# A change to a kernel

A Trainium2 kernel in raw Bass. Each change is traced through the code before it is run; then its result is given, and at the end why.

## The inputs

From the reference program:

~~~python
D_MODEL = 1024
BATCH = 1
SEQ = 256
DEPTH = 2
HEAD_DIM = 64
N_HEADS_A = 4
N_HEADS_B = 4
N_HEADS_C = 4
N_HEADS_D = 4
N_KV_D = 2
DIFF_DIM = HEAD_DIM // 2
IDX_HEADS = 8
IDX_DIM = 64
TOPK_MAX = 256
WINDOW = 128
BLOCK = 128
D_FF = 4 * D_MODEL
D_PLE = 256
ROPE_THETA = 10000.0
EPS = 1e-6
NEG_INF = -1e30
MIX_WIDTH = (N_HEADS_A + N_HEADS_B + N_HEADS_C + N_HEADS_D) * HEAD_DIM
SPLIT_WIDTHS = (
    N_HEADS_A * HEAD_DIM, N_HEADS_A * HEAD_DIM, N_HEADS_A * HEAD_DIM,
    IDX_HEADS * IDX_DIM, IDX_DIM, IDX_HEADS,
    N_HEADS_B * HEAD_DIM, N_HEADS_B * HEAD_DIM, N_HEADS_B * HEAD_DIM,
    N_HEADS_B,
    N_HEADS_C * HEAD_DIM, N_HEADS_C * HEAD_DIM, N_HEADS_C * HEAD_DIM,
    N_HEADS_D * HEAD_DIM, N_KV_D * HEAD_DIM, N_KV_D * HEAD_DIM,
)
D_IN = sum(SPLIT_WIDTHS)
ATTN_GROUPS = ((128, 1), (512, 4), (2048, 16))
N_GROUPS = len(ATTN_GROUPS)
HEADS_PER_GROUP = 6
N_ATTN_HEADS = N_GROUPS * HEADS_PER_GROUP
ATTN_WIDTH = N_ATTN_HEADS * HEAD_DIM
def setup_inputs(seed=0):
    out = dict(first_inputs(seed))
    for name, value in second_inputs(seed + 1).items():
        if name != "x":
            out[name + "_2"] = value
    return out
def setup_inputs(seed=0):
    import zlib
    import numpy as np
    out = dict(_drawn_inputs(seed))
    spreads = {}
    factors = {'lambda_q2': 5.467,
     'diff_subln': 2.851,
     'norm_pre_mlp': 2.765,
     'norm_post_mlp': 2.983,
     'rel_bias_2': 8.0,
     'b_in_2': 8.0,
     'sinks': 4.735}
    for name, (base, spread) in spreads.items():
        noise = np.random.default_rng([zlib.crc32(name.encode()), seed]).standard_normal(out[name].shape)
        drawn = base * np.exp(spread * noise) if base else spread * noise
        out[name] = __import__('jax').numpy.asarray(drawn.astype(out[name].dtype))
    for name, factor in factors.items():
        out[name] = (out[name] * factor).astype(out[name].dtype)
    return out
~~~

## The kernel

This version passes the check below. Parts that the changes do not touch are left out, as marked.

~~~python
import math
from contextlib import ExitStack
import numpy as np
import concourse.bass as bass
from concourse import mybir
F32 = mybir.dt.float32
F32R = mybir.dt.float32r
BF16 = mybir.dt.bfloat16
I32 = mybir.dt.int32
ALU = mybir.AluOpType
ACT = mybir.ActivationFunctionType
AX = mybir.AxisListType
P = 128
DM = 1024
S = 256
TILES = S // P
DEPTH = 2
KB = DM // P
COLS = 512
UK = 4
UNIT = UK * COLS
RAW = 4
PARTS = 2
HD = 64
EPS = 1e-6
LN_EPS = 1e-5
NEG = -1e30
# ... lines 28 to 30 left out
A_Q, A_K, A_V, A_IQ, A_IK, A_IW = 0, 256, 512, 768, 1280, 1344
B_Q, B_K, B_V, B_F = 1352, 1608, 1864, 2120
C_Q, C_K, C_V = 2124, 2380, 2636
D_Q, D_K, D_V = 2892, 3148, 3276
D_IN = 3404
# ... lines 36 to 41 left out
ATTN_W = 1152
HG = 6
GROUPS = ((128, 1), (512, 4), (2048, 16))
RQ0 = 3 * ATTN_W
SEG1 = 7
LAST2 = RQ0 - 6 * COLS
IN2 = 11648
RH, RDV = 4, 512
YA_W = 384
# ... lines 51 to 53 left out
V_RET, V_GATE, V_AP, V_RP, V_OUT, V_FFN, UNITS2 = 14, 30, 46, 48, 56, 60, 104
T_QK, T_JOB, T_MIX, T_N2, T_P, T_MLP, T_PX, TS1 = 4, 11, 30, 34, 38, 40, 56, 60
T2_QK, T2_JOB, T2_YA, T2_RET, T2_YB, T2_M, T2_FX, T2_FFN, TS2 = 4, 13, 31, 34, 42, 50, 54, 58, 80
# ... lines 57 to 70 stand in the diff
    if t <= T2_QK:
        return t
    return t - (T2_YA - T2_QK) - (0 if t <= T2_RET else T2_YB - T2_RET)
class Tally:
    def __init__(self, sem, per, credit=0, step=1):
        self.sem, self.per, self.credit, self.step = sem, per, credit, step
    def at(self, blk, layer, k):
        base = self.credit + (DEPTH * self.per[0] if blk else 0)
        return layer * (self.per[blk] * self.step) + (k + base) * self.step
def constants():
    i = np.arange(P)
    c = {}
    ident = np.eye(P, dtype=np.float32)
    tri = (np.arange(S)[:, None] <= np.arange(S)[None, :]).astype(np.float32)
# ... lines 85 to 91 stand in the diff
                             np.where(i[None] > i[:, None], 0.0, NEG)], 1).astype(np.float32)
# ... lines 93 to 100 left out
    c["c_rot"] = np.ascontiguousarray(np.stack([tile_rows(np.cos(ang)), tile_rows(np.sin(ang))], 1)).astype(np.float32)
# ... lines 102 to 109 left out
    ok = np.concatenate([np.tile((dist >= 0) & (d <= w) & (d % s == 0), (HG, 1)) for w, s in GROUPS])
    c["c_onehot"] = onehot
    c["c_ok"] = np.stack([ok.astype(np.float32), np.where(ok, 0.0, NEG).astype(np.float32)], 1)
    lam0 = np.array([0.8 - 0.6 * math.exp(-0.3 * n) for n in range(DEPTH)])
# ... lines 114 to 120 stand in the diff
        def psum(name, shape):
            return ctx.enter_context(nc.psum_tensor(name, shape, F32))
        def sem(name):
            return ctx.enter_context(nc.semaphore(name))
# ... lines 125 to 128 left out
        XH = sb("XH", [P, KB, S], F32R)
        XL = sb("XL", [P, KB, S], F32R)
        MH = sb("MH", [P, UK, S], F32R)
        ML = sb("ML", [P, UK, S], F32R)
        YH = sb("YH", [P, KB, S], F32R)
        YL = sb("YL", [P, KB, S], F32R)
        gains = sb("gains", [P, 2, DM])
        arena = sb("arena", [P, 17100])
        def room(lo, *dims):
            n = int(np.prod(dims))
            ap = arena[:, lo:lo + n]
            if len(dims) == 1:
                return ap
            names = "abcd"[:len(dims)]
            kw = {names[i]: dims[i] for i in range(1, len(dims))}
            return ap.rearrange(f"p ({' '.join(names)}) -> p {' '.join(names)}", **kw)
        Z = room(0, TILES, D_IN)
        DUP = room(6808, TILES, 384)
        QT = room(7576, 21, S)
        PR = room(12952, 2, 4, S)
        PT = room(15000, 2, TILES, 512)
# ... lines 150 to 156 left out
        TMP = room(2048, TILES, COLS)
# ... lines 158 to 173 stand in the diff
        TMP2 = room(12288, TILES, COLS)
        H2 = room(0, TILES, 256)
        swap = sb("swap", [P, 2, COLS])
        BIN = swap[:]
# ... lines 178 to 188 stand in the diff
        freq = sb("freq", [P, 96])
# ... lines 190 to 199 left out
        mx, nm, ls = (sb(n, [P, 12, 4]) for n in ("mx", "nm", "ls"))
        rl, es, ds_ = (sb(n, [P, 12, 4]) for n in ("rl", "es", "ds_"))
# ... lines 202 to 207 left out
        G = psum("G", [P, 4, 512])
        T = psum("T", [P, 2, 512])
        A = psum("A", [P, 2, 512])
# ... lines 211 to 214 left out
        s_used = Tally(sem("s_used"), (UNITS1, UNITS2), credit=PARTS)
        s_half = Tally(sem("s_half"), (2, 2))
        s_evac = Tally(sem("s_evac"), (CH1, 29), credit=2)
        s_t = Tally(sem("s_t"), (TS1, TS2))
        s_thi = Tally(sem("s_thi"), (TS1 - 26, TS2 - 35))
        s_tfree = Tally(sem("s_tfree"), (TS1, TS2), credit=2)
        s_x = Tally(sem("s_x"), (3, 2), credit=1)
# ... lines 222 to 237 left out
        s_log = Tally(sem("s_log"), (len(JOBS1), len(JOBS2)))
        s_nm = Tally(sem("s_nm"), (len(JOBS1), len(JOBS2)))
        s_exp = Tally(sem("s_exp"), (len(JOBS1), len(JOBS2)), credit=2)
        s_pv = Tally(sem("s_pv"), (len(JOBS1), len(JOBS2)))
        s_o = Tally(sem("s_o"), (len(JOBS1), len(JOBS2)), credit=2)
# ... lines 243 to 245 left out
        s_gain = Tally(sem("s_gain"), (2, 4), step=16)
        s_p = Tally(sem("s_p"), (1, 0), step=16)
        s_pp = Tally(sem("s_pp"), (2, 0), credit=2)
# ... lines 249 to 255 stand in the diff
        s_ro = Tally(sem("s_ro"), (0, RH))
# ... lines 257 to 263 left out
        s_const3 = sem("s_const3")
# ... lines 265 to 268 left out
        s_sin = sem("s_sin")
# ... lines 270 to 279 stand in the diff
                sp.wait_ge(s_lo.sem, s_lo.at(blk, L, u - RAW + 1))
                dst = raw[:, slot, 0:kb * cols].rearrange("p (k n) -> p k n", n=cols)
                return sp.dma_start(dst, src).then_inc(s_raw[slot].sem, 16)
# ... lines 283 to 285 left out
            def const(dst, src, sem_=s_const):
                sp.dma_start(dst, src).then_inc(sem_, 16)
# ... lines 288 to 335 left out
            with sp.Fori(0, DEPTH) as L:
# ... lines 337 to 349 left out
                    w_in_chunks(i, 0, 0, 0)
# ... lines 351 to 376 stand in the diff
# ... lines 377 to 419 left out
        def size(blk, c):
# ... lines 421 to 424 left out
            if c in (V_AP, V_AP + 1):
# ... lines 426 to 434 stand in the diff
# ... lines 435 to 445 left out
        def pair(n):
            return A[:, :, :] if n == 2 else G[:, 2 * n:2 * n + 2, :]
        @block.tensor
        def _(pe):
# ... lines 450 to 467 left out
            def bank_pair(n, cols=COLS):
                return lambda m: pair(n)[:, m, 0:cols]
            def chunk(blk, L, i, c, group, cols=COLS, hx=XH, lx=XL):
                for k in range(2):
                    unit(blk, L, i, c + k, hx, lx, UK * k, UK, cols, bank_pair(group, cols), k == 0, k == 1)
            def transposes(blk, L, i, t, blocks):
                pe.wait_ge(s_tfree.sem, s_tfree.at(blk, L, 2 * i + t - 1))
                for n, src in enumerate(blocks):
                    tr = nc.tensor.transpose(T[:, t % 2, n * P:(n + 1) * P], src, ident[:])
                tr.then_inc(s_t.sem, 1)
            def both(src, blocks):
                return [src[:, m, b * P:(b + 1) * P] for b in blocks for m in range(TILES)]
            def first_chunk(blk, L, c, t, xh, x, group=0):
                for k, (ready, n) in enumerate(((s_xh, xh), (s_x, x))):
                    pe.wait_ge(ready.sem, ready.at(blk, L, n))
                    turn(blk, L, 0, t + 2 * k, X[:, :, k * COLS:(k + 1) * COLS], UK)
                for k in range(2):
                    pe.wait_ge(s_tfree.sem, s_tfree.at(blk, L, t + 2 + 2 * k))
                    unit(blk, L, 0, c + k, XH, XL, UK * k, UK, COLS, bank_pair(group), k == 0, k == 1)
            def second_chunk(blk, L, c, between):
                unit(blk, L, 0, c, XH, XL, 0, UK, COLS, bank_pair(0), True, False)
                between()
                unit(blk, L, 0, c + 1, XH, XL, UK, UK, COLS, bank_pair(0), False, True)
            def turn(blk, L, i, t, src, nblocks, per=2):
                for b in range(0, nblocks, per):
                    transposes(blk, L, i, t + b // per, both(src, range(b, min(b + per, nblocks))))
            def job_outputs(blk, L, q, jobs, t0):
                kind, m, x = jobs[q]
                pe.wait_ge(s_tfree.sem, s_tfree.at(blk, L, t0 + job_end(jobs, q)))
# ... lines 497 to 521 stand in the diff
            pe.wait_ge(s_xin, 64)
            pe.wait_ge(s_bvec, 1)
            def logits1(L, q):
                kind, m, x = JOBS1[q]
# ... lines 526 to 529 left out
                if kind in "CD":
# ... lines 531 to 537 stand in the diff
                    dst = logit(q, u)
                    if kind == "C":
                        qb, kb = 13 + u // 2, 15 + u // 2
                        part = slice(32 * (2 * x + u % 2), 32 * (2 * x + u % 2) + 32)
# ... lines 542 to 555 left out
# ... lines 556 to 574 stand in the diff
                    if beside:
                        beside(q, False)
                    if q < len(jobs):
                        logits(L, q)
                    if beside:
                        beside(q, True)
                    if 1 <= q <= len(jobs):
                        job_turn(blk, L, q - 1, jobs, t0, probs)
                    if q >= 2:
                        job_outputs(blk, L, q - 2, jobs, t0)
# ... lines 585 to 680 left out
            with pe.Fori(0, DEPTH) as L:
                def w_in_chunk(i, c, u):
                    pe.wait_ge(s_evac.sem, s_evac.at(1, L, 2 * i + c - 1))
                    chunk(1, L, i, u, c % 2)
                first_chunk(1, L, 0, 0, 0, 0)
                with pe.Fori(0, 2) as i:
                    for c in range(1, 3):
# ... lines 688 to 703 stand in the diff
                            o = A[:, h % 2, 0:S] if kt == 0 else A[:, h % 2, S:S + P]
                            mm = nc.tensor.matmul(o, QTR[:, 8 + 2 * h + b, kt * P:(kt + 1) * P],
                                                  QTR[:, 2 * h + b, kt * P:S], start=b == 0, stop=b == 1)
                    mm.then_inc(s_sc.sem, 1)
                def outputs(h):
                    v = lambda kt: VR[:, kt, h * RDV:(h + 1) * RDV]
# ... lines 710 to 723 stand in the diff
# ... lines 724 to 782 left out
        def _(act):
            def act_(out_, in_, func, **kw):
                return nc.scalar.activation(out_, in_, func, **kw)
            def hi(blk, L, i, c):
                n, slot = size(blk, c), c % RAW
                act.wait_ge(s_raw[slot].sem, landed(blk, L, i, c))
                act.wait_ge(s_used.sem, s_used.at(blk, L, 4 * i + c - 1))
                act_(whi[:, c % PARTS, 0:n], raw[:, slot, 0:n], ACT.Copy).then_inc(s_hi.sem, 1)
            def his(blk, L, i, *cs):
                for c in cs:
                    hi(blk, L, i, c)
# ... lines 794 to 805 left out
            def turn_copy(blk, L, t, n, dst):
                for b in range(0, n, 2):
# ... lines 808 to 810 left out
                    act_(dst[:, b:b + k, :], T[:, tt % 2, 0:k * S].rearrange("p (k s) -> p k s", s=S),
                         ACT.Copy).then_inc(s_tfree.sem, 1)
            def root(blk, L, k, norm, n):
                act.wait_ge(s_ms.sem, s_ms.at(blk, L, k))
                act_(stat[:, 1, norm, 0:n], stat[:, 0, norm, 0:n], ACT.Sqrt).then_inc(s_sd.sem, 1)
            def exps(blk, L, q, jobs, probs):
# ... lines 817 to 840 stand in the diff
                const(subln, a["diff_subln"].rearrange("l n -> (l n)").partition_broadcast(P))
            act.sem_inc(s_exp.sem, s_exp.credit)
            act.wait_ge(s_tab, 1)
            act_(lsum, lsum, ACT.Exp).then_inc(s_le, 1)
# ... lines 845 to 847 left out
# ... lines 848 to 856 stand in the diff
                hi(0, L, 0, 0)
                turn_hi(0, L, 0, 2, UK, XH[:, UK:KB], gain=prec[:, 0, UK:KB])
                hi(0, L, 0, 1)
                act.wait_ge(s_x.sem, s_x.at(0, L, 0))
# ... lines 861 to 864 left out
                def project(i, c, cols=COLS):
                    act.wait_ge(s_used.sem, s_used.at(0, L, 4 * i + 2 * c + 2))
                    for m in range(TILES):
                        dst = Z[:, m, c * COLS:c * COLS + cols] if isinstance(i, int) else \
                            Z[:, m, bass.ds(i * 1024 + c * COLS, cols)]
                        src = pair(2 if c == CH1 - 1 else c % 2)[:, m, 0:cols]
                        ins = act_(dst, src, ACT.Copy, scale=stat[:, 2, 0, m:m + 1])
                    ins.then_inc(s_evac.sem, 1)
# ... lines 873 to 934 left out
                def inner(i, j, used, bank=0):
                    act.wait_ge(s_used.sem, s_used.at(0, L, 4 * i + used))
                    for m in range(TILES):
                        ins = act_(H[:, m, :], pair(bank)[:, m, :], ACT.Relu, scale=stat[:, 2, 3, m:m + 1])
# ... lines 939 to 945 stand in the diff
# ... lines 946 to 969 left out
            with act.Fori(0, DEPTH) as L:
# ... lines 971 to 974 left out
# ... lines 975 to 988 stand in the diff
                    act.wait_ge(s_evac.sem, s_evac.at(1, L, c + 1))
                    act_(dst, src, func).then_inc(s_sz.sem, 1)
# ... lines 991 to 1031 left out
                root(1, L, 6, 3, 2)
# ... lines 1033 to 1039 stand in the diff
                tt(lamv[:, n * 128:n * 128 + 64], lamv[:, n * 128:n * 128 + 64], lamv[:, n * 128 + 64:n * 128 + 128], ALU.mult)
            pool.drain()
            half = 16
# ... lines 1043 to 1068 left out
            with pool.Fori(0, DEPTH) as L:
# ... lines 1070 to 1077 left out
                ts(cur[:, 8:12], cur[:, 4:8], 1.0 / SCALE["D"], None, ALU.mult).then_inc(s_cur.sem, 1)
# ... lines 1079 to 1089 left out
                pool.wait_ge(s_evac.sem, s_evac.at(0, L, CH1))
                rope(pool, nc.gpsimd, RTP, D_K, 2, HD, 0)
                pool.drain()
                for kv in range(2):
                    for r in range(2):
# ... lines 1095 to 1100 stand in the diff
            def lo(blk, L, i, c):
                n, slot = size(blk, c), c % RAW
                dve.wait_ge(s_hi.sem, s_hi.at(blk, L, 4 * i + c + 1))
                tt(wlo[:, c % PARTS, 0:n], raw[:, slot, 0:n], whi[:, c % PARTS, 0:n].bitcast(F32),
                   ALU.subtract).then_inc(s_lo.sem, 1)
            def los(blk, L, i, *cs):
                for c in cs:
                    lo(blk, L, i, c)
# ... lines 1109 to 1129 left out
            def prep(blk, L, q, jobs):
# ... lines 1131 to 1141 stand in the diff
                if kind == "D":
# ... lines 1143 to 1145 left out
                if kind == "D":
# ... lines 1147 to 1155 stand in the diff
                    nc.vector.tensor_copy(dst[:, q % 2, kt, 0:w], T[:, t % 2, 0:w]).then_inc(s_tfree.sem, 1)
# ... lines 1157 to 1168 stand in the diff
                nc.vector.reciprocal(rl[:, q, :], ls[:, q, :])
                dve.drain()
                src = A[:, q % 2, 0:4 * HD].rearrange("p (u d) -> p u d", d=HD)
# ... lines 1172 to 1184 left out
            def run_jobs(blk, L, jobs, t0, dst, beside=None):
                for q in range(len(jobs) + 2):
                    if q < len(jobs):
                        prep(blk, L, q, jobs)
                    if 1 <= q <= len(jobs):
                        copy_turned(blk, L, q - 1, jobs, t0, dst)
                    if q >= 2:
                        outputs(blk, L, q - 2, jobs)
                    if beside:
                        beside(q)
# ... lines 1195 to 1211 left out
                stt(out=sind[:], in0=turns, scalar=-c, in1=sind[:], op0=ALU.mult, op1=ALU.add)
# ... lines 1213 to 1230 stand in the diff
            dve.drain()
            dve.sem_inc(s_xh.sem, 1)
            dve.sem_inc(s_x.sem, 1)
# ... lines 1234 to 1246 left out
            with dve.Fori(0, DEPTH) as L:
# ... lines 1248 to 1252 left out
                invert(0, L, 1, 0, 2).then_inc(s_rs.sem, 1)
# ... lines 1254 to 1260 stand in the diff
                for r in range(2):
# ... lines 1262 to 1306 left out
                    ts(LF[:, 4], LF[:, 3], -1.0 / SCALE["B"], None, ALU.mult).then_inc(s_lf.sem, 1)
# ... lines 1308 to 1318 left out
                def beside(q):
                    if q == 0:
                        lo(0, L, 0, 13)
                    elif q == 3:
                        dve.wait_ge(s_evac.sem, s_evac.at(0, L, CH1))
                        rope(dve, nc.vector, RT, D_Q, 4, HD, 0).then_inc(s_rope.sem, 1)
                    if q in (0, 1, 4, 5):
                        pick(1, TOPK // 4)
                    if q == 5:
                        mask(1)
                    elif q in (6, 7):
                        lo(0, L, 0, 8 + q)
# ... lines 1331 to 1405 left out
            with dve.Fori(0, DEPTH) as L:
                turn_lo(1, L, 0, 0, KB, XH, XL)
                los(1, L, 0, 0, 1)
# ... lines 1409 to 1433 stand in the diff
                    cos, sin = (rot[:, n].unsqueeze(2).to_broadcast([P, TILES, 2, P]) for n in range(2))
                    u = RTR[:]
                    tt(u[:, 0], x2, sin, ALU.mult)
                    tt(u[:, 1], x1, sin, ALU.mult)
                    dve.drain()
                    tt(x1, x1, cos, ALU.mult)
                    tt(x2, x2, cos, ALU.mult)
                    dve.drain()
# ... lines 1442 to 1459 stand in the diff
                        decayed(2 * (c - 12) + 1)
# ... lines 1461 to 1586 left out
~~~

## The check

Each version is built for the chip and then run in the instruction-level simulator with its race detector on. The run must end, and the outputs must be finite and agree with the reference within bounds. A version can fail by a data race, a semaphore race, a deadlock, NaN or inf, wrong values, a read of memory that it has not written, or a refusal by the build. The simulator fills memory that was never written with NaN and refuses most reads of bytes that still belong to an earlier tile.

## Change 1, to the kernel above

~~~diff
--- before.py
+++ after.py
@@ -57,14 +57,17 @@
 JOBS1 = [("B", 0, 0), ("A", 0, 0), ("B", 1, 0), ("C", 0, 0), ("C", 1, 0), ("C", 0, 1), ("C", 1, 1),
          ("A", 1, 0), ("D", 0, 0), ("D", 1, 0)]
 Q_TURN_C, Q_TURN_D = 1, 5
-JOBS2 = [("E", m, h) for h in range(HG) for m in range(TILES)]
+JOBS2 = [("E", m, pair) for pair in range(HG // 2) for m in range(TILES)]
+ATT_UNITS = 8
 MIXCOL = {"A": 0, "B": 256, "C": 512, "D": 768}
 SCALE = {"A": HD ** -0.5, "B": HD ** -0.5, "C": (HD // 2) ** -0.5, "D": HD ** -0.5, "E": HD ** -0.5}
 def job_banks(jobs, q):
-    between = 2 * (q >= Q_TURN_C) + 2 * (q >= Q_TURN_D) if jobs is JOBS1 else 0
+    if jobs is JOBS2:
+        return sum(2 * (m + 1) for _, m, _ in jobs[:q])
+    between = 2 * (q >= Q_TURN_C) + 2 * (q >= Q_TURN_D)
     return sum(m + 1 for _, m, _ in jobs[:q]) + between
 def job_end(jobs, q):
-    return job_banks(jobs, q) + jobs[q][1] + 1
+    return job_banks(jobs, q) + (2 if jobs is JOBS2 else 1) * (jobs[q][1] + 1)
 def split_no(blk, t):
     if blk == 0:
         return t if t <= T_QK else t - (T_MIX - T_QK)
@@ -85,7 +88,6 @@
     causal = np.where(np.arange(S)[None, :] <= np.arange(S)[:, None], 0.0, NEG).astype(np.float32)
     tile_rows = lambda a: np.ascontiguousarray(a.reshape(TILES, P, -1).transpose(1, 0, 2))
     c["c_ident"] = ident
-    c["c_flip"] = np.ascontiguousarray(ident[::-1])
     c["c_tri"] = tile_rows(tri)
     c["c_causal"] = tile_rows(causal)
     c["c_masks"] = np.stack([np.where(i[None] <= i[:, None], 0.0, NEG),
@@ -114,7 +116,7 @@
     c["c_lam"] = np.concatenate([lam0, 1.0 - lam0]).astype(np.float32)
     return c
 def program(nc, a, out):
-    bias_rows = nc.dram_tensor("bias_rows", (2, 18, 512), F32R, kind="Internal").ap()
+    bias_rows = nc.dram_tensor("bias_rows", (18, P, 512), F32, kind="Internal").ap()
     with ExitStack() as ctx:
         def sb(name, shape, dt=F32):
             return ctx.enter_context(nc.sbuf_tensor(name, shape, dt))
@@ -158,16 +160,18 @@
         PP = room(4096, TILES, DM)
         SG = room(8192, TILES, COLS)
         PB = room(14400, TILES, D_PLE)
-        Z2 = room(0, TILES, RQ0)
+        ZQK = room(0, TILES, 2 * ATTN_W)
+        ZV = room(4608, TILES, ATTN_W)
         QT2 = room(6912, 18, S)
-        PR2 = room(11520, 2, 3, S)
-        PT2 = room(13056, 2, TILES, 384)
+        PR2 = room(11520, 2, 3, P), room(12288, 2, 3, S)
+        PT2 = room(13824, 2, 1, 384), room(14592, 2, TILES, 384)
+        YA = room(16128, TILES, YA_W)
         BR = YH, YL
         QK = room(0, TILES, 2048)
         VR = room(4096, TILES, 2048)
         QTR = room(8192, 16, S)
         SCT = room(12288, RH, 384)
-        RTR = room(13056, 2, TILES, 2, P)
+        RTR = gains[:].rearrange("p a b -> p (a b)")[:, 0:1024].rearrange("p (a m h d) -> p a m h d", a=2, m=TILES, h=2)
         GZ = room(8192, TILES, COLS)
         SZ = room(9216, TILES, COLS)
         M = room(10240, TILES, DM)
@@ -178,11 +182,12 @@
         tri = swap[:, 0].rearrange("p (m s) -> p m s", m=TILES)
         causal = swap[:, 1].rearrange("p (m s) -> p m s", m=TILES)
         ident = sb("ident", [P, P])
-        flip = sb("flip", [P, P], F32R)
         identb = sb("identb", [P, P], BF16)
         maskb = sb("maskb", [P, 2, P], BF16)
         amask = sb("amask", [P, TILES, S], BF16)
         decay = sb("decay", [P, RH, 2, P])
+        rowsb = decay[0:18].rearrange("p a b c -> p (a b c)")[:, 0:512]
+        rowsb_of = lambda g: decay[HG * g:HG * g + HG].rearrange("p a b c -> p (a b c)")[:, 0:512]
         rot = sb("rot", [P, 2, TILES, P])
         cosd = sb("cosd", [P, TILES, 96])
         sind = sb("sind", [P, TILES, 96])
@@ -249,7 +254,7 @@
         s_sg = Tally(sem("s_sg"), (4, 0))
         s_sgf = Tally(sem("s_sgf"), (2, 0), credit=1)
         s_bin = [Tally(sem(f"s_bin{n}"), (0, n0), step=16) for n, n0 in ((0, 12), (1, 11))]
-        s_br = [Tally(sem(f"s_br{n}"), (0, 6), step=32) for n in (0, 1)]
+        s_br = [Tally(sem(f"s_br{n}"), (0, 2 - n), step=16) for n in (0, 1)]
         s_rot = Tally(sem("s_rot"), (0, 4))
         s_sc = Tally(sem("s_sc"), (0, RH))
         s_sd2 = Tally(sem("s_sd2"), (0, RH))
@@ -270,10 +275,13 @@
         s_bmm = sem("s_bmm")
         s_bvec = sem("s_bvec")
         s_brow = sem("s_brow")
+        s_dec = sem("s_dec")
+        s_seen = sem("s_seen")
+        s_tile = sem("s_tile")
         s_le = sem("s_le")
         s_out = sem("s_out")
         block = ctx.enter_context(nc.Block())
-        N_CONST, N_CONST2 = 7, 5
+        N_CONST, N_CONST2 = 7, 4
         @block.sync
         def _(sp):
             def unit(blk, L, u, src, kb, cols, slot):
@@ -351,26 +359,16 @@
                 for k in range(2):
                     unit(1, L, 12 + k, rows(w, L, 512 * k, UK, 6 * COLS, LAST2), UK, LAST2, k)
                 bias_in(6, 6 * COLS, LAST2, 0)
-                sp.wait_ge(s_x.sem, s_x.at(1, L, 0))
-                for n, name in enumerate(("ln1_g_2", "ln1_b_2")):
-                    sp.dma_start(gains[:, n:n + 1, :], a[name][bass.ds(L, 1), :].partition_broadcast(P)).then_inc(
-                        s_gain.sem, 16)
                 w_in_chunks(0, V_RET, 7, RQ0, 1)
-                sp.wait_ge(s_brow, 32)
-                sp.wait_ge(s_t.sem, s_t.at(1, L, T2_QK))
-                for q, (_, m, h) in enumerate(JOBS2):
-                    if q >= 2:
-                        sp.wait_ge(s_log.sem, s_log.at(1, L, q - 1))
-                    n = (m + 1) * P
-                    for part in range(2):
-                        src = bass.AP(bias_rows.tensor, (18 * part + h) * 512 + (1 - m) * P,
-                                      [[1, P], [HG * 512, 3], [1, n]]).bitcast(F32)
-                        sp.dma_start(BR[part][:, 3 * (q % 2):3 * (q % 2) + 3, 0:n].bitcast(F32), src).then_inc(s_br[q % 2].sem, 16)
                 with sp.Fori(0, 3) as i:
                     w_in_chunks(i, V_RET + 2, 8, RQ0 + COLS)
                 w_in_chunks(0, V_RET + 14, 14, RQ0 + 7 * COLS, 1)
                 with sp.Fori(0, 4) as i:
                     w_in_chunks(i, V_GATE, 15, RQ0 + 8 * COLS)
+                sp.wait_ge(s_rot.sem, s_rot.at(1, L, 4))
+                for n, name in enumerate(("ln1_g_2", "ln1_b_2")):
+                    sp.dma_start(gains[:, n:n + 1, :], a[name][bass.ds(L, 1), :].partition_broadcast(P)).then_inc(
+                        s_gain.sem, 16)
                 for n in range(2):
                     unit(1, L, V_AP + n, rows(a["w_attn_proj_2"], L, 0, 3, n * COLS, COLS), 3, COLS, (V_AP + n) % RAW)
                 for n in range(8):
@@ -426,9 +424,13 @@
                 return 3 * COLS
             small_unit = c >= UNITS2 - 2 or (c >= V_FFN + 4 and c % RAW < 2)
             return 2 * COLS if small_unit else UNIT
-        def logit_set(q):
-            g = G[:, 2 * (q % 2):2 * (q % 2) + 2, :]
-            return g.rearrange("p b (u s) -> p (b u) s", s=S)
+        def logit_set(q, x):
+            m = JOBS2[q][1]
+            n = (m + 1) * P
+            g = G[:, 2 * x:2 * x + 2, :].rearrange("p b s -> p (b s)")
+            return g[:, 0:3 * n].rearrange("p (g s) -> p g s", g=3)
+        def heads_out(q):
+            return T[:, q % 2, 3 * P:4 * P]
         def logit(q, u):
             return G[:, 2 * (q % 2) + u % 2, u // 2 * S:(u // 2 + 1) * S]
         def rope(eng, engine, scratch, col, heads, d, tab):
@@ -497,25 +499,35 @@
                 if jobs is JOBS1 and q == 0:
                     pe.wait_ge(s_evac.sem, s_evac.at(0, L, CH1))
                 pe.wait_ge(s_o.sem, s_o.at(blk, L, q - 1))
-                for u in range(3 if kind == "E" else 4):
+                if kind == "E":
+                    for h in range(2):
+                        for g in range(3):
+                            for kt in range(m + 1):
+                                mm = nc.tensor.matmul(heads_out(q)[:, h * HD:(h + 1) * HD],
+                                                      PT2[m][:, h, kt, g * P:(g + 1) * P],
+                                                      ZV[:, kt, (g * HG + 2 * x + h) * HD:][:, 0:HD],
+                                                      start=g == 0 and kt == 0, stop=g == 2 and kt == m)
+                    mm.then_inc(s_pv.sem, 1)
+                    return
+                for u in range(4):
                     for kt in range(m + 1):
-                        if kind == "E":
-                            v = Z2[:, kt, 2 * ATTN_W + (u * HG + x) * HD:][:, 0:HD]
-                            mm = nc.tensor.matmul(A[:, q % 2, 0:HD], PT2[:, q % 2, kt, u * P:(u + 1) * P], v,
-                                                  start=(u == 0 and kt == 0), stop=(u == 2 and kt == m))
-                        else:
-                            col = {"A": A_V + u * HD, "B": B_V + u * HD, "D": D_V + u // 2 * HD,
-                                   "C": C_V + (2 * (u // 2) + x) * HD}[kind]
-                            mm = nc.tensor.matmul(A[:, q % 2, u * HD:(u + 1) * HD], PT[:, q % 2, kt, u * P:(u + 1) * P],
-                                                  Z[:, kt, col:col + HD], start=kt == 0, stop=kt == m)
+                        col = {"A": A_V + u * HD, "B": B_V + u * HD, "D": D_V + u // 2 * HD,
+                               "C": C_V + (2 * (u // 2) + x) * HD}[kind]
+                        mm = nc.tensor.matmul(A[:, q % 2, u * HD:(u + 1) * HD], PT[:, q % 2, kt, u * P:(u + 1) * P],
+                                              Z[:, kt, col:col + HD], start=kt == 0, stop=kt == m)
                 mm.then_inc(s_pv.sem, 1)
             def job_turn(blk, L, q, jobs, t0, probs):
                 kind, m, _ = jobs[q]
                 pe.wait_ge(s_exp.sem, s_exp.at(blk, L, q + 1))
                 for kt in range(m + 1):
                     t = t0 + job_banks(jobs, q) + kt
-                    transposes(blk, L, 0, t, [probs[:, q % 2, u, kt * P:(kt + 1) * P]
-                                              for u in range(3 if kind == "E" else 4)])
+                    transposes(blk, L, 0, t, [probs[:, q % 2, u, kt * P:(kt + 1) * P] for u in range(4)])
+            def pair_turn(L, q, kt):
+                m = JOBS2[q][1]
+                pe.wait_ge(s_exp.sem, s_exp.at(1, L, q + 1))
+                for h in range(2):
+                    t = T2_JOB + job_banks(JOBS2, q) + 2 * kt + h
+                    transposes(1, L, 0, t, [PR2[m][:, h, g, kt * P:(kt + 1) * P] for g in range(3)])
             pe.wait_ge(s_bconst, 48)
             nc.tensor.matmul(T[0:18, 0, :], arena[0:32, 256:274], arena[0:32, 512:1024], start=True, stop=True).then_inc(s_bmm, 1)
             pe.sem_inc(s_used.sem, s_used.credit)
@@ -531,7 +543,7 @@
                     q0 = Q_TURN_C if kind == "C" else Q_TURN_D
                     pe.wait_ge(s_tfree.sem, s_tfree.at(0, L, T_JOB + job_banks(JOBS1, q0)))
                 if kind == "B":
-                    pe.wait_ge(s_const3, 64)
+                    pe.wait_ge(s_const3, 48)
                     pe.wait_ge(s_lf.sem, s_lf.at(0, L, 3))
                 pe.wait_ge(s_exp.sem, s_exp.at(0, L, q - 1))
                 for u in range(4):
@@ -556,19 +568,15 @@
                     mm = nc.tensor.matmul(dst[:, m * P:n], identb[:], maskb[:, 0], start=False, stop=True)
                 mm.then_inc(s_log.sem, 1)
             def logits2(L, q):
-                _, m, h = JOBS2[q]
+                _, m, j = JOBS2[q]
                 n = (m + 1) * P
-                part = slice(HD * (h % 2), HD * (h % 2) + HD)
-                pe.wait_ge(s_exp.sem, s_exp.at(1, L, q - 1))
-                pe.wait_ge(s_br[q % 2].sem, s_br[q % 2].at(1, L, q // 2 + 1))
-                dst = logit_set(q)
+                pe.wait_ge(s_nm.sem, s_nm.at(1, L, q))
                 for g in range(3):
-                    b = 3 * g + h // 2
-                    nc.tensor.matmul(dst[:, g, 0:n], QT2[part, b, m * P:(m + 1) * P], QT2[part, 9 + b, 0:n],
-                                     start=True, stop=False)
-                    for b_part in range(2):
-                        mm = nc.tensor.matmul(dst[:, g, 0:n], flip[:], BR[b_part][:, 3 * (q % 2) + g, 0:n],
-                                              start=False, stop=b_part == 1)
+                    for h in range(2):
+                        part = slice(HD * h, HD * (h + 1))
+                        b = 3 * g + j
+                        mm = nc.tensor.matmul(logit_set(q, h)[:, g, :], QT2[part, b, m * P:(m + 1) * P],
+                                              QT2[part, 9 + b, 0:n], start=True, stop=True)
                 mm.then_inc(s_log.sem, 1)
             def run_jobs(blk, L, jobs, t0, logits, probs, beside=None):
                 for q in range(len(jobs) + 2):
@@ -688,16 +696,28 @@
                         w_in_chunk(i, c, 2 * c)
                 w_in_chunk(0, 5, 10)
                 pe.wait_ge(s_evac.sem, s_evac.at(1, L, 5))
-                turn(1, L, 0, T2_QK, Z2, 18)
-                chunk(1, L, 0, 12, 2, LAST2)
-                def v_there(q, logits_made):
-                    if q == 2 and logits_made:
-                        pe.wait_ge(s_evac.sem, s_evac.at(1, L, SEG1))
-                pe.wait_ge(s_tfree.sem, s_tfree.at(1, L, T2_JOB))
-                pe.wait_ge(s_evac.sem, s_evac.at(1, L, 6))
-                run_jobs(1, L, JOBS2, T2_JOB, logits2, PR2, v_there)
-                pe.wait_ge(s_o.sem, s_o.at(1, L, len(JOBS2)))
-                turn(1, L, 0, T2_YA, Z2, 3, per=1)
+                turn(1, L, 0, T2_QK, ZQK, 18)
+                chunk(1, L, 0, 12, 0, LAST2)
+                def ret_unit(u):
+                    if u == 0:
+                        pe.wait_ge(s_tfree.sem, s_tfree.at(1, L, T2_JOB))
+                    elif u % 2 == 0:
+                        pe.wait_ge(s_evac.sem, s_evac.at(1, L, SEG1 + u // 2))
+                    unit(1, L, 0, V_RET + u, XH, XL, UK * (u % 2), UK, COLS, bank_pair(2), u % 2 == 0, u % 2 == 1)
+                ret_unit(0)
+                pe.wait_ge(s_evac.sem, s_evac.at(1, L, SEG1))
+                for q in range(len(JOBS2) + 2):
+                    turned = 1 <= q <= len(JOBS2)
+                    if turned:
+                        pair_turn(L, q - 1, 0)
+                    if q < len(JOBS2):
+                        logits2(L, q)
+                    if turned and JOBS2[q - 1][1]:
+                        pair_turn(L, q - 1, 1)
+                    if q >= 2:
+                        job_outputs(1, L, q - 2, JOBS2, T2_JOB)
+                    if q + 1 < ATT_UNITS:
+                        ret_unit(q + 1)
                 def scores(h):
                     for kt in range(TILES):
                         for b in range(2):
@@ -710,14 +730,14 @@
                     nc.tensor.matmul(A[:, 0], SCT[:, h, 0:P], v(0), start=True, stop=True)
                     nc.tensor.matmul(A[:, 1], SCT[:, h, P:S], v(0), start=True, stop=False)
                     nc.tensor.matmul(A[:, 1], SCT[:, h, S:S + P], v(1), start=False, stop=True).then_inc(s_ro.sem, 1)
-                with pe.Fori(0, 2) as i:
-                    for c in range(2):
-                        w_in_chunk(i, SEG1 + c, V_RET + 2 * c)
                 w_in_chunk(0, 11, V_RET + 8)
+                pe.wait_ge(s_o.sem, s_o.at(1, L, len(JOBS2)))
+                turn(1, L, 0, T2_YA, YA, 3, per=1)
                 pe.wait_ge(s_rot.sem, s_rot.at(1, L, 4))
                 turn(1, L, 0, T2_RET, QK, 16)
                 w_in_chunk(0, 12, V_RET + 10)
                 pe.wait_ge(s_tfree.sem, s_tfree.at(1, L, T2_YB))
+                pe.wait_ge(s_evac.sem, s_evac.at(1, L, 11))
                 scores(0)
                 scores(1)
                 w_in_chunk(0, 13, V_RET + 12)
@@ -817,24 +837,32 @@
                 kind, m, _ = jobs[q]
                 n = (m + 1) * P
                 act.wait_ge(s_nm.sem, s_nm.at(blk, L, q + 1))
-                src = logit_set(q)
-                if kind == "E":
-                    act_(probs[:, q % 2, :, 0:n], src[:, 0:3, 0:n], ACT.Exp, bias=nm[:, q, 0:1], scale=SCALE[kind],
-                         accum_out=ls[:, q, 0:1]).then_inc(s_exp.sem, 1)
-                    return
                 if kind == "D":
                     act_(es[:, q, :], ds_[:, q, :], ACT.Exp)
                 for u in range(4):
                     ins = act_(probs[:, q % 2, u, 0:n], logit(q, u)[:, 0:n], ACT.Exp, bias=nm[:, q, u:u + 1],
                                scale=SCALE[kind], accum_out=ls[:, q, u:u + 1])
                 ins.then_inc(s_exp.sem, 1)
+            def pair_exps(L, q):
+                m = JOBS2[q][1]
+                act.wait_ge(s_nm.sem, s_nm.at(1, L, q + 1))
+                for h in range(2):
+                    ins = act_(PR2[m][:, h], PR2[m][:, h], ACT.Exp, bias=nm[:, q, h:h + 1], scale=SCALE["E"],
+                               accum_out=ls[:, q, h:h + 1])
+                ins.then_inc(s_exp.sem, 1)
+            def pair_copies(L, q):
+                m = JOBS2[q][1]
+                for kt in range(m + 1):
+                    for h in range(2):
+                        t = T2_JOB + job_banks(JOBS2, q) + 2 * kt + h
+                        act.wait_ge(s_t.sem, s_t.at(1, L, t + 1))
+                        act_(PT2[m][:, h, kt], T[:, t % 2, 0:384], ACT.Copy).then_inc(s_tfree.sem, 1)
             def const(dst, src, sem_=s_const2):
                 act.dma_start(dst, src).then_inc(sem_, 16)
             with nc.allow_non_contiguous_dma(reason="small parameters"):
                 const(arena[0:32, 256:274], a["rel_bias_2"], s_bconst)
                 const(arena[0:32, 512:1024], a["c_onehot"], s_bconst)
                 const(arena[0:18, 1024:2048].rearrange("p (a b) -> p a b", a=2), a["c_ok"], s_bconst)
-                const(arena[:, 2560:2688], a["c_flip"])
                 const(room(0, 2, P), a["c_masks"])
                 const(bforget, a["b_forget"].rearrange("l n -> (l n)").partition_broadcast(P))
                 const(sink, a["sinks"].rearrange("l n -> (l n)").partition_broadcast(P))
@@ -848,9 +876,8 @@
             act_(sind[:], sind[:], ACT.Sin).then_inc(s_sin, 1)
             act.wait_ge(s_xin, 64)
             act.wait_ge(s_bvec, 1)
-            for n in range(2):
-                act.dma_start(bias_rows[n].bitcast(F32), BR[n][0:18, 0:2, :].rearrange("p k s -> p (k s)").bitcast(
-                    F32)).then_inc(s_brow, 16)
+            for g in range(3):
+                act.dma_start(bias_rows[g::3], rowsb_of(g).unsqueeze(1).to_broadcast([HG, P, 512])).then_inc(s_brow, 16)
             with act.Fori(0, DEPTH) as L:
                 act.wait_ge(s_cur.sem, s_cur.at(0, L, 1))
                 turn_hi(0, L, 0, 0, UK, XH, gain=prec[:, 0])
@@ -939,7 +966,6 @@
                     ins.then_inc(s_act.sem, 1)
                 hi(0, L, 0, U_MLP + 2)
                 inner(0, 0, U_MLP + 2, 2)
-                act.wait_ge(s_brow, 32)
                 turn_hi(0, L, 0, T_P, 2, YH, per=1)
                 hi(0, L, 0, U_MLP + 3)
                 turn_hi(0, L, 0, T_MLP, UK, MH)
@@ -975,14 +1001,15 @@
                 his(1, L, 0, 10, 11, 12)
                 turn_copy(1, L, T2_QK, 18, QT2)
                 hi(1, L, 0, 13)
-                for q in range(len(JOBS2)):
-                    exps(1, L, q, JOBS2, PR2)
-                    if q in (2, 4):
-                        hi(1, L, 0, 13 + q // 2)
+                his(1, L, 0, V_RET, V_RET + 1)
+                for q in range(len(JOBS2) + 2):
+                    if 1 <= q <= len(JOBS2):
+                        pair_copies(L, q - 1)
+                    hi(1, L, 0, V_RET + 2 + q)
+                    if q < len(JOBS2):
+                        pair_exps(L, q)
+                hi(1, L, 0, V_RET + 10)
                 turn_hi(1, L, 0, T2_YA, 3, MH, per=1)
-                with act.Fori(0, 2) as i:
-                    his(1, L, i, V_RET + 2, V_RET + 3, V_RET + 4, V_RET + 5)
-                hi(1, L, 0, V_RET + 10)
                 turn_copy(1, L, T2_RET, 16, QTR)
                 his(1, L, 0, *range(V_RET + 11, V_GATE + 2))
                 def gate(c, func, dst, src):
@@ -1033,7 +1060,7 @@
         @block.gpsimd
         def _(pool):
             tt, ts = nc.gpsimd.tensor_tensor, nc.gpsimd.tensor_scalar
-            for dst, src in ((tri, "c_tri"), (causal, "c_causal"), (decay[:], "c_decay"), (rot[:], "c_rot")):
+            for dst, src in ((tri, "c_tri"), (causal, "c_causal"), (rot[:], "c_rot")):
                 pool.dma_start(dst, a[src]).then_inc(s_const3, 16)
             pool.wait_ge(s_const, 16 * N_CONST)
             for n in range(2):
@@ -1095,6 +1122,17 @@
                         ins = nc.gpsimd.tensor_copy(DUP[:, :, P + (2 * kv + r) * HD:P + (2 * kv + r + 1) * HD],
                                                     Z[:, :, D_K + kv * HD:D_K + (kv + 1) * HD])
                 ins.then_inc(s_prope.sem, 1)
+            pool.wait_ge(s_brow, 48)
+            pool.dma_start(decay[:], a["c_decay"]).then_inc(s_dec, 16)
+            with pool.Fori(0, DEPTH) as L:
+                def bias_tiles(j, free):
+                    pool.wait_ge(*free)
+                    pool.sem_inc(s_tile, 1)
+                    src = bass.AP(bias_rows.tensor, 6 * j * P * 512 + P - 1, [[511, P], [P * 512, 6], [1, S]])
+                    pool.dma_start(BR[j % 2][:, 0:6, :].bitcast(F32), src).then_inc(s_br[j % 2].sem, 16)
+                bias_tiles(0, (s_t.sem, s_t.at(1, L, T2_QK)))
+                bias_tiles(1, (s_t.sem, s_t.at(1, L, T2_QK)))
+                bias_tiles(2, (s_nm.sem, s_nm.at(1, L, 2)))
         @block.vector
         def _(dve):
             tt, ts, stt = nc.vector.tensor_tensor, nc.vector.tensor_scalar, nc.vector.scalar_tensor_tensor
@@ -1131,11 +1169,6 @@
                 kind, m, _ = jobs[q]
                 n = (m + 1) * P
                 dve.wait_ge(s_log.sem, s_log.at(blk, L, q + 1))
-                if kind == "E":
-                    nc.vector.tensor_reduce(mx[:, q, 0:1], logit_set(q)[:, 0:3, 0:n], AX.XY, ALU.max)
-                    dve.drain()
-                    ts(nm[:, q, 0:1], mx[:, q, 0:1], -SCALE[kind], None, ALU.mult).then_inc(s_nm.sem, 1)
-                    return
                 g = G[:, 2 * (q % 2):2 * (q % 2) + 2, :].rearrange("p b (h s) -> p h b s", s=S)
                 nc.vector.tensor_reduce(mx[:, q, :].rearrange("p (h b) -> p h b", b=2), g[:, :, :, 0:n], AX.X, ALU.max)
                 dve.drain()
@@ -1147,9 +1180,29 @@
                     dve.drain()
                     ins = tt(ds_[:, q, :], cur[:, 4:8], nm[:, q, :], ALU.add)
                 ins.then_inc(s_nm.sem, 1)
+            def pair_prep(L, q):
+                _, m, j = JOBS2[q]
+                if m == 0:
+                    dve.wait_ge(s_br[j % 2].sem, s_br[j % 2].at(1, L, j // 2 + 1))
+                dve.wait_ge(s_log.sem, s_log.at(1, L, q + 1))
+                dve.sem_inc(s_seen, 1)
+                for h in range(2):
+                    bias = BR[j % 2][:, 3 * h:3 * h + 3, P * (1 - m):S].bitcast(F32)
+                    nc.vector.tensor_tensor_reduce(PR2[m][:, h], logit_set(q, h), bias, 1.0, 2 * NEG, ALU.add, ALU.max,
+                                                   mx[:, q, h:h + 1])
+                dve.drain()
+                ts(nm[:, q, 0:2], mx[:, q, 0:2], -SCALE["E"], None, ALU.mult).then_inc(s_nm.sem, 1)
+            def pair_outputs(L, q):
+                _, m, j = JOBS2[q]
+                dve.wait_ge(s_pv.sem, s_pv.at(1, L, q + 1))
+                nc.vector.reciprocal(rl[:, q, 0:2], ls[:, q, 0:2])
+                dve.drain()
+                tt(YA[:, m, 2 * j * HD:2 * (j + 1) * HD].rearrange("p (h d) -> p h d", h=2),
+                   heads_out(q).rearrange("p (h d) -> p h d", h=2),
+                   rl[:, q, 0:2].unsqueeze(2).to_broadcast([P, 2, HD]), ALU.mult).then_inc(s_o.sem, 1)
             def copy_turned(blk, L, q, jobs, t0, dst):
                 kind, m, _ = jobs[q]
-                w = (3 if kind == "E" else 4) * P
+                w = 4 * P
                 for kt in range(m + 1):
                     t = t0 + job_banks(jobs, q) + kt
                     dve.wait_ge(s_t.sem, s_t.at(blk, L, t + 1))
@@ -1157,12 +1210,6 @@
             def outputs(blk, L, q, jobs):
                 kind, m, x = jobs[q]
                 dve.wait_ge(s_pv.sem, s_pv.at(blk, L, q + 1))
-                if kind == "E":
-                    nc.vector.reciprocal(rl[:, q, 0:1], ls[:, q, 0:1])
-                    dve.drain()
-                    ts(Z2[:, m, x * HD:(x + 1) * HD], A[:, q % 2, 0:HD], rl[:, q, 0:1], None,
-                       ALU.mult).then_inc(s_o.sem, 1)
-                    return
                 if kind == "D":
                     tt(ls[:, q, :], ls[:, q, :], es[:, q, :], ALU.add)
                     dve.drain()
@@ -1213,18 +1260,11 @@
             dve.drain()
             ts(sind[:], sind[:], 3.1415925, -3.1415925, ALU.min, ALU.max).then_inc(s_ang, 1)
             dve.wait_ge(s_const2, 16 * N_CONST2)
-            nc.vector.tensor_copy(flip[:], arena[:, 2560:2688])
             ok = arena[0:18, 1024:2048].rearrange("p (a b) -> p a b", a=2)
-            rowsb = arena[0:18, 2048:2560]
             dve.wait_ge(s_bmm, 1)
             tt(rowsb, T[0:18, 0, :], ok[:, 0], ALU.mult)
             dve.drain()
-            tt(rowsb, rowsb, ok[:, 1], ALU.add)
-            dve.drain()
-            parts = [b[0:18, 0:2, :].rearrange("p k s -> p (k s)") for b in BR]
-            nc.vector.tensor_copy(parts[0], rowsb)
-            dve.drain()
-            tt(parts[1], rowsb, parts[0].bitcast(F32), ALU.subtract).then_inc(s_bvec, 1)
+            tt(rowsb, rowsb, ok[:, 1], ALU.add).then_inc(s_bvec, 1)
             nc.vector.tensor_copy(maskb[:], room(0, 2, P))
             dve.wait_ge(s_xin, 64)
             nc.vector.tensor_copy(identb[:], ident[:])
@@ -1254,7 +1294,7 @@
                 los(0, L, 0, *range(2, 8))
                 dve.wait_ge(s_evac.sem, s_evac.at(0, L, 3))
                 dve.wait_ge(s_rot0, 1)
-                dve.wait_ge(s_const3, 64)
+                dve.wait_ge(s_const3, 48)
                 rope(dve, nc.vector, RT, A_IQ, 9, HD, 0)
                 ts(IW[:], Z[:, :, A_IW:A_IW + IDX_HEADS], IDX_HEADS ** -0.5 * HD ** -0.5, None, ALU.mult)
                 dve.drain()
@@ -1409,25 +1449,23 @@
                 def project(i, c, dst, cols=COLS):
                     dve.wait_ge(s_used.sem, s_used.at(1, L, 4 * i + 2 * c + 2))
                     dve.wait_ge(s_bin[c % 2].sem, s_bin[c % 2].at(1, L, i + c // 2 + 1))
-                    bank = 2 if c == SEG1 - 1 else c % 2
+                    bank = 2 if SEG1 <= c < SEG1 + ATT_UNITS // 2 else c % 2
                     tt(dst, pair(bank)[:, :, 0:cols], BIN[:, c % 2, 0:cols].unsqueeze(1).to_broadcast([P, TILES, cols]),
                        ALU.add).then_inc(s_evac.sem, 1)
                 with dve.Fori(0, 2) as i:
                     for c in range(2):
                         los(1, L, i, 2 * c + 2, 2 * c + 3)
-                        project(i, c, Z2[:, :, bass.ds(i * 1024 + c * COLS, COLS)])
+                        project(i, c, ZQK[:, :, bass.ds(i * 1024 + c * COLS, COLS)])
                 los(1, L, 0, 10, 11)
-                project(0, 4, Z2[:, :, 4 * COLS:5 * COLS])
+                dve.wait_ge(s_used.sem, s_used.at(1, L, 10))
+                dve.wait_ge(s_bin[0].sem, s_bin[0].at(1, L, 3))
+                half = BIN[:, 0, :].unsqueeze(1).to_broadcast([P, TILES, COLS])
+                tt(ZQK[:, :, 2048:2304], pair(0)[:, :, 0:256], half[:, :, 0:256], ALU.add)
+                tt(ZV[:, :, 0:256], pair(0)[:, :, 256:512], half[:, :, 256:512], ALU.add).then_inc(s_evac.sem, 1)
                 lo(1, L, 0, 12)
-                project(0, 5, Z2[:, :, 5 * COLS:6 * COLS])
+                project(0, 5, ZV[:, :, 256:768])
                 lo(1, L, 0, 13)
-                def beside(q):
-                    if q == 1:
-                        project(0, 6, Z2[:, :, 6 * COLS:6 * COLS + LAST2], LAST2)
-                    elif q in (3, 5):
-                        lo(1, L, 0, 14 + q // 5)
-                run_jobs(1, L, JOBS2, T2_JOB, PT2, beside)
-                turn_lo(1, L, 0, T2_YA, 3, MH, ML, per=1)
+                project(0, 6, ZV[:, :, 768:1152], LAST2)
                 def rotate(i, c):
                     x = QK[:, :, bass.ds(i * 1024 + c * COLS, COLS)].rearrange("p m (h e d) -> p m h e d", e=2, d=P)
                     x1, x2 = x[:, :, :, 0], x[:, :, :, 1]
@@ -1442,18 +1480,30 @@
                     tt(x1, x1, u[:, 0], ALU.subtract)
                     ins = tt(x2, x2, u[:, 1], ALU.add)
                     return ins
-                with dve.Fori(0, 2) as i:
-                    for c in range(2):
-                        los(1, L, i, V_RET + 2 + 2 * c, V_RET + 3 + 2 * c)
-                        project(i, SEG1 + c, QK[:, :, bass.ds(i * 1024 + c * COLS, COLS)])
+                los(1, L, 0, V_RET, V_RET + 1)
+                dve.wait_ge(s_dec, 16)
+                for q in range(len(JOBS2) + 2):
+                    c = q // 2
+                    if q % 2:
+                        project(0, SEG1 + c, QK[:, :, c * COLS:(c + 1) * COLS])
+                    if q < len(JOBS2):
+                        pair_prep(L, q)
+                    lo(1, L, 0, V_RET + 2 + q)
+                    if q >= 2:
+                        pair_outputs(L, q - 2)
+                    if q % 2:
                         dve.drain()
-                        rotate(i, c).then_inc(s_rot.sem, 1)
+                        rotate(0, c).then_inc(s_rot.sem, 1)
+                lo(1, L, 0, V_RET + 10)
+                turn_lo(1, L, 0, T2_YA, 3, MH, ML, per=1)
+                lo(1, L, 0, V_RET + 11)
                 def decayed(h):
                     dve.wait_ge(s_sc.sem, s_sc.at(1, L, h + 1))
                     tt(SCT[:, h, 0:S], A[:, h % 2, 0:S], decay[:, h].rearrange("p a b -> p (a b)"), ALU.mult)
                     tt(SCT[:, h, S:S + P], A[:, h % 2, S:S + P], decay[:, h, 0], ALU.mult).then_inc(s_sd2.sem, 1)
                 for c in range(11, 15):
-                    los(1, L, 0, 2 * c + 2, 2 * c + 3)
+                    if c > 11:
+                        los(1, L, 0, 2 * c + 2, 2 * c + 3)
                     project(0, c, VR[:, :, (c - 11) * COLS:(c - 10) * COLS])
                     if c in (12, 13):
                         decayed(2 * (c - 12))
~~~

### Trace

1. Hunks in order.
   - `JOBS2` becomes 6 pair jobs; `job_banks` and `job_end` count two turns per key tile.
   - `c_flip` and `flip` go. `bias_rows` becomes (18,128,512) F32.
   - The arena is split into `ZQK`, `ZV`, `PR2`, `PT2`, `YA`. `RTR` moves into `gains`, and `rowsb` into `decay`.
   - `s_br` becomes step 16 with counts (2,1). `s_dec`, `s_seen`, `s_tile` are new. `N_CONST2` is 4.
   - SP loses the bias tile loads, and its ln1 gains load moves after `s_rot` 4.
   - `logit_set(q, x)` uses G; `heads_out` uses T columns 384:512.
   - PE interleaves `pair_turn`, `logits2`, `job_outputs`, `ret_unit` (bank A).
   - ACT gets `pair_exps` and `pair_copies`. Pool loads decay and bias tiles. DVE gets `pair_prep` and `pair_outputs`, and `project` changes banks.

2. Turn counts. `job_banks` for q=0..5 is 0,2,6,8,12,14 and the end is 18. T2_JOB 13 + 18 = 31 = T2_YA, so the Tally constants still fit. The 18 QK blocks take 9 turns, 4+9=13.

3. Constants. Pool issues three `s_const3` DMAs and both waits are 48. The default ACT constants are masks, bforget, sink and subln: 4, matching `N_CONST2`. Nothing printed still reads `c_flip`.

4. Bias addressing. `bias_rows[g::3]` takes heads 0..5 of group g, so row 3h+g is written. Tile j starts at row 6j, hence BR slot 3h+g for heads 2j and 2j+1. Partition p reads offset 511p+127+s, which is copy p, element 127-p+s, at most 382. For m=0 the slice starts at 128. The old flip form gave 127-p+(1-m)128+s, the same number. Three writes reach `s_brow` 48, on which Pool waits.

5. `decay` reuse. DVE writes `rowsb`, `s_bvec` releases the ACT DMAs, Pool waits 48 and then loads decay, and DVE waits `s_dec` 16. The old `s_brow` wait before writing YH protected a read of YH that is gone.

6. BR reuse. Tile 2 overwrites BR[0] after `s_nm` 2, so jobs 0 and 1 have read it. `s_br[0]` targets are counts 1 and 2, `s_br[1]` target is 1. Tile 2 cannot be in flight with tile 0, because `s_nm` 1 follows the wait for tile 0. Each layer's tiles 0 and 1 wait for the fresh layer's `s_t` 4, behind the previous PE matmuls.

7. Arena. ZQK 0..4608, ZV ..6912, QT2 ..11520, PR2 ..12288 and ..13824, PT2 ..14592 and ..16128, YA ..16896, under 17100. QK (0..4096) is first written at DVE q=1, after all QK turns. VR (4096..8192) waits for units 22 and 23, which PE runs after the last outputs. Chunk 4 splits at 2304 into ZQK and ZV[0:256]; chunks 5 and 6 fill 256:768 and 768:1152.

8. PR2 and PT2 by m. `pair_prep(q)` overwrites the buffer of q-2 after `s_log` q+1; PE issued all turns of q-2 before `logits2(q)`. `pair_copies(q)` overwrites PT2 of q-2 after `s_t` of turns that follow `job_outputs(q-2)` on PE. Both close.

9. Does the unit pipeline deadlock? q=0: ACT hi(16) needs unit 14 used, which `ret_unit(0)` did. q=1: DVE project 7 needs units 14 and 15; then PE unit 16 passes at evac 8. q=6: hi(22) needs unit 20, used at PE q=5; unit 21 is used at q=6. q=7: hi(23) needs unit 21, and project 10 has its 22 units. hi(24) needs unit 22, issued after the loop, whose lo came at q=6. lo(25) waits for hi(25), after the QTR copies; these need YA turns and `s_rot` 4, both available by then. No cycle.

10. Banks G and A. `logits2(q)` waits `s_nm` q, so DVE has left both G pairs. Chunk 11 into G pair 1 comes after `pair_turn(5)`, which waits on `s_exp` and so on `s_nm` 6. Chunks 7 to 10 use A on both PE and DVE, and scores wait for evac 11. Chunk 6 uses pair 0 on both sides.

11. Gains as RTR. The 1024 columns fit in 2048. The new ln1 DMA waits `s_rot` 4, after the last rotate reads `u`. Lines that consume the gains are left out, but first use belongs after the out projection.

12. Bank T: is `heads_out` alone in its bank? It is `T[:, q % 2, 3 * P:4 * P]`, beside turns at `T[:, t % 2, 0:384]`. At PE step 2, job 1 (m=1) has turns t=15,16,17,18. Transposing t=18 waits only for turns through 16 to be copied. Then `job_outputs(0)` waits `t0 + job_end(jobs, 0)` = 15, i.e. turns through 14, and `s_o` at -1, met by credit. It writes T bank 0, while ACT's `act_(PT2[m][:, h, kt], T[:, t % 2, 0:384], ...)` for t=18 reads T bank 0. No wait separates them. Bytes are disjoint, but the Trainium skill's PSUM page says a TensorE write and a ScalarE read in one bank and quadrant at once collide even at disjoint columns.

13. The same on DVE. `pair_outputs(q-2)` reads T bank q%2 after `pair_prep(q)` has signalled `s_nm`. ACT may finish `pair_exps(q)`, and `pair_turn(q, 0)` then writes both T banks, waiting on `s_exp` and `s_tfree` only, not on `s_o`. For q=2 this is a second unordered pair in one bank.

14. Do flags harm values there? Transposes clear bits, but each accumulation of `heads_out` runs uninterrupted on PE, and finished sums keep their data. Without the collision the values would stand.

15. Weighing. Addresses, counts and order elsewhere close. What stands is T sharing a bank between PE output writes and ACT copies, with no ordering semaphore, at every m=1 job. The byte ranges never overlap, so a byte-only detector would let it go; that is the uncertainty. By the bank rule the forecast is a PSUM bank conflict in the pair loop of the second block.

Verdict before the run: it fails with a data race (chance of passing: 46 in 100).

### Result

The version failed with a data race.

~~~text
PsumBankConflict: PSUM bank conflict (core 0): Activation READ(T) and the earlier PE WRITE(T) both use PSUM bank 4, partitions 0-31, and nothing orders them: the earlier instruction is PE instruction #3955 and engine Activation is only synchronized with PE instructions through #3949.
Prior Instruction I-3252 :  PE Matmult out=[dt.float32@T_set+448:[[1024, 128], [1, 64]]] in=[dt.float32@arena_set+5440:[[17100, 128], [1, 64]], dt.float32@arena_set+14464:[[17100, 128], [1, 128]]] start_tensor_calc=False stop_tensor_calc=True tile_size=(128, 128) tile_position=(0, 0)  update:S[s_pv]++1
Current Instruction I-6082 : ACT Activation wait:S[s_t]>=R[Activation_tmp_6079] out=[dt.float32@arena_set+15744:[[17100, 128], [1, 384]]] in=[dt.float32@T_set:[[1024, 128], [1, 384]], 0, 1, 0] func=ActivationFunctionType.Copy  update:S[s_tfree]++1
~~~

## Trying a fix

Step 12, with step 13 as its DVE side: `T_set+448` is job 0's second head, and ACT's output 15744 is job 1's `PT2[1][:, 1, 1]`, turn 18. PE must wait for copies before `heads_out`; later turns must wait for `s_o`.

~~~diff
--- before.py
+++ after.py
@@ -501,4 +501,6 @@
                 pe.wait_ge(s_o.sem, s_o.at(blk, L, q - 1))
                 if kind == "E":
+                    last = min(q + 1, len(jobs) - 1)
+                    pe.wait_ge(s_tfree.sem, s_tfree.at(blk, L, t0 + job_end(jobs, last)))
                     for h in range(2):
                         for g in range(3):
@@ -525,4 +527,5 @@
             def pair_turn(L, q, kt):
                 m = JOBS2[q][1]
+                pe.wait_ge(s_o.sem, s_o.at(1, L, q - 1))
                 pe.wait_ge(s_exp.sem, s_exp.at(1, L, q + 1))
                 for h in range(2):
~~~

Every issued turn is copied before PE writes `heads_out`, and DVE has read each result before another turn enters T, so ACT, PE and DVE take turns in both banks. The awaited copies belong to turns issued earlier in the same step, and the awaited `s_o` to outputs of the step before, so no cycle appears. The risk is a later fault in unprinted lines or in the ring of `ret_unit` waits, which had not yet run through. Chance of passing: 77 in 100.

The patched version failed with a semaphore race.

~~~text
SemaphoreRace: PE (I-3667) waits for semaphore $111 s_tfree >= 156, which can be met by DVE (I-8027) (incremented it to 156) and also by Activation (I-6224) (incremented it to 157): on hardware the wait may pass after either.
~~~

### A second try, on top of the first

The first fault is gone; another one that it hid now shows. With credit 2 and `DEPTH` times `TS1`, 120, value 156 is count 34 of layer 0, which `transposes` awaits for t=35 before overwriting the bank of turn 33. DVE frees turn 33 in `turn_lo(1, L, 0, T2_YA, 3, MH, ML, per=1)`; ACT frees turn 34 in `turn_copy(1, L, T2_RET, 16, QTR)`, giving 157. Turn 34 awaits only count 33, so ACT may increment before DVE does. Formerly `turn_lo` preceded the rotations, and PE's wait for `s_rot` 4 covered it; the change moved `turn_lo` behind them. PE must therefore await count `T2_RET` before turn 34, which puts every ACT increment after that wait. Moving `turn_lo` back would break the pair loop's interleaving.

~~~diff
--- before.py
+++ after.py
@@ -738,4 +738,5 @@
                 turn(1, L, 0, T2_YA, YA, 3, per=1)
                 pe.wait_ge(s_rot.sem, s_rot.at(1, L, 4))
+                pe.wait_ge(s_tfree.sem, s_tfree.at(1, L, T2_RET))
                 turn(1, L, 0, T2_RET, QK, 16)
                 w_in_chunk(0, 12, V_RET + 10)
~~~

Counts 32 to 34 come from DVE alone, and ACT's next increment needs turn 34, now issued after the wait. The other handover, from ACT's job turns to the YA turns, is covered by `s_o`, which follows PE's wait for turn 30. No cycle arises: DVE's `turn_lo` needs only YA turns already issued and ACT's `turn_hi`, which precedes `turn_copy`. A similar loss of order in unprinted lines remains the main risk. Chance of passing: 80 in 100.

The patched version passed the check.

The run confirms that both reported faults are gone under the check; the patched version was not run on a chip. The patch cures them. It gives up overlap: outputs wait for ACT's copies in both banks, and a job's turns wait for earlier outputs to be read. "earlier in the same step" is false at step 7, which issues no turn. "PE must therefore" is too strong: an untested alternative is an ACT wait for count `T2_RET` before its `turn_copy`. The bodies of `turn_hi` and `turn_lo` are left out, so that DVE alone gives counts 32 to 34 rests on the calls and on the second message, which shows DVE's increment to 156.

## Why change 1 failed

**Bank.** The deciding rule is in the first message and the Trainium skill's PSUM page: TensorE writes and ScalarE reads in one bank and quadrant must be ordered, even at disjoint columns. Before the change the job outputs went to `A[:, q % 2, 0:HD]`, so in that loop T held only turns, which `s_t` and `s_tfree` ordered. The page reports an error status and, for most colliding readers, wrong data on trn2, so on a chip this overlap could give both (not run).

**Semaphore.** A wait for at least a count, where the increments are of equal size as here, is safe only if each increment it did not count is ordered after the wait or after the increments it counted. Here the two came from different engines. With the early pass, PE could overwrite a T bank that DVE had yet to read.

The trace in hindsight. Step 12 decided the first fault.

Step 15 is false in scope: "at every m=1 job". `job_outputs(1)` follows the turns t=19,20 of job 2, which has m=0, and waits only through turn 18, so the copy of t=19 in bank 1 is unordered too. Outputs 0 to 4 are all exposed.

Step 15's "order elsewhere close" is false as well. Step 9 looked at the YA turns and `s_rot` 4 for a cycle only, and no step asked which engine's `s_tfree` increment meets the wait.

Step 13's second pair holds by the code, though neither message names it. The patched version closes it through the `s_o` wait in `pair_turn`.

The doubt about "a byte-only detector" is settled: the message goes by bank and partitions.

Step 11 rested on left-out lines: where the gains are first used is a guess.

To carry over. When matmul results are moved into a PSUM bank that also holds rotating transposes, check that any two accesses by different engines to one bank and quadrant are ordered, reads against reads included, even where the columns are disjoint. When a consumer's work is moved behind a signal whose wait used to cover it, check which engines' increments can now meet each count that it fed.
